# A change to a kernel

A Trainium2 kernel in Tile. Each change is traced through the code before it is run; then its result is given, and at the end why.

## The inputs

From the reference program:

~~~python
D_MODEL = 1024
BATCH = 1
SEQ = 512
DEPTH = 2
N_EVEN = (DEPTH + 1) // 2
N_ODD = DEPTH // 2
D_FF = 2816
EPS = 1e-6
RWKV_HEADS = 8
RWKV_HD = 64
RWKV_DIM = RWKV_HEADS * RWKV_HD
LORA_W = 64
LORA_A = 64
LORA_G = 128
RWKV_COLS = 3 * RWKV_DIM + LORA_W + LORA_A + LORA_G
RWKV_SPLITS = (RWKV_DIM, 2 * RWKV_DIM, 3 * RWKV_DIM, 3 * RWKV_DIM + LORA_W, 3 * RWKV_DIM + LORA_W + LORA_A)
LNX_EPS = 64e-5
MOBA_HEADS = 8
MOBA_HD = 64
MOBA_DIM = MOBA_HEADS * MOBA_HD
MOBA_BLOCK = 256
MOBA_TOPK = 3
Q_CHUNK = 16
MOBA_COLS = 3 * MOBA_DIM
EVEN_IN = RWKV_COLS + MOBA_COLS
EVEN_MIX = RWKV_DIM + MOBA_DIM
HG_HEADS = 8
HG_DK = 128
HG_DV = 128
HG_FDIM = HG_HEADS * HG_DK
HG_VDIM = HG_HEADS * HG_DV
HG_CHUNK = 64
ODD_IN = 2 * HG_FDIM + 2 * HG_VDIM
kernel_name = 'hybrid_rwkv7_moba_hgrn2_macaron'
_drawn_inputs = setup_inputs
def setup_inputs(seed: int = 0) -> dict:
    key = jax.random.key(seed)
    ks = jax.random.split(key, 32)
    f32 = jnp.float32
    nrm = lambda k, shape, scale: scale * jax.random.normal(k, shape, f32)
    D, F = D_MODEL, D_FF
    return {
        'x': jax.random.normal(ks[0], (BATCH, SEQ, D), f32),
        'norm_g': 1.0 + nrm(ks[1], (DEPTH, 3, D), 0.02),
        'ffn1_wg': nrm(ks[2], (DEPTH, D, F), D ** -0.5),
        'ffn1_wu': nrm(ks[3], (DEPTH, D, F), D ** -0.5),
        'ffn1_wd': nrm(ks[4], (DEPTH, F, D), F ** -0.5),
        'ffn2_wg': nrm(ks[5], (DEPTH, D, F), D ** -0.5),
        'ffn2_wu': nrm(ks[6], (DEPTH, D, F), D ** -0.5),
        'ffn2_wd': nrm(ks[7], (DEPTH, F, D), F ** -0.5),
        'ev_w_in': nrm(ks[8], (N_EVEN, D, EVEN_IN), D ** -0.5),
        'ev_w_out': nrm(ks[9], (N_EVEN, EVEN_MIX, D), EVEN_MIX ** -0.5),
        'rw_mu': jax.random.uniform(ks[10], (N_EVEN, RWKV_COLS), f32),
        'rw_w0': jax.random.uniform(ks[11], (N_EVEN, RWKV_DIM), f32, -5.0, 1.0),
        'rw_w2': nrm(ks[12], (N_EVEN, LORA_W, RWKV_DIM), 0.1),
        'rw_a0': nrm(ks[13], (N_EVEN, RWKV_DIM), 0.1),
        'rw_a2': nrm(ks[14], (N_EVEN, LORA_A, RWKV_DIM), LORA_A ** -0.5),
        'rw_g2': nrm(ks[15], (N_EVEN, LORA_G, RWKV_DIM), LORA_G ** -0.5),
        'rw_k_k': 0.85 + nrm(ks[16], (N_EVEN, RWKV_DIM), 0.05),
        'rw_k_a': 1.0 + nrm(ks[17], (N_EVEN, RWKV_DIM), 0.05),
        'rw_r_k': nrm(ks[18], (N_EVEN, RWKV_HEADS, RWKV_HD), 0.1),
        'rw_lnx_w': 1.0 + nrm(ks[19], (N_EVEN, RWKV_DIM), 0.02),
        'rw_lnx_b': nrm(ks[20], (N_EVEN, RWKV_DIM), 0.02),
        'od_w_in': nrm(ks[21], (N_ODD, D, ODD_IN), D ** -0.5),
        'od_w_out': nrm(ks[22], (N_ODD, HG_VDIM, D), HG_VDIM ** -0.5),
        'hg_norm_w': 1.0 + nrm(ks[23], (N_ODD, HG_VDIM), 0.02),
        'hg_lb_logits': nrm(ks[24], (DEPTH, HG_FDIM), 0.1),
        'final_g': 1.0 + nrm(ks[25], (D,), 0.02),
    }
def setup_inputs(seed=0):
    import zlib
    import numpy as np
    out = dict(_drawn_inputs(seed))
    spreads = {}
    factors = {'rw_a0': 3.291,
     'rw_k_k': 3.554,
     'rw_lnx_w': 5.854,
     'rw_lnx_b': 4.09,
     'hg_norm_w': 6.941,
     'final_g': 2.805}
    for name, (base, spread) in spreads.items():
        noise = np.random.default_rng([zlib.crc32(name.encode()), seed]).standard_normal(out[name].shape)
        drawn = base * np.exp(spread * noise) if base else spread * noise
        out[name] = __import__('jax').numpy.asarray(drawn.astype(out[name].dtype))
    for name, factor in factors.items():
        out[name] = (out[name] * factor).astype(out[name].dtype)
    return out
~~~

## The kernel

This version passes the check below. Parts that the changes do not touch are left out, as marked.

~~~python
from contextlib import ExitStack
import numpy as np
import concourse.bass as bass
import concourse.tile as tile
from concourse import mybir
F32 = mybir.dt.float32
F32R = mybir.dt.float32r
I32 = mybir.dt.int32
U8 = mybir.dt.uint8
AF = mybir.ActivationFunctionType
ALU = mybir.AluOpType
AX = mybir.AxisListType
PSUM = bass.MemoryType.PSUM
D = 1024
S = 512
KT = 8
FT = 22
N = 256
GRP = ((0, 4), (4, 8), (8, 12), (12, 16), (16, 19), (19, 22))
EXPM05 = 0.6065306597126334
EPS = 1e-6
LNX_EPS = 64e-5
AHEAD = 2
LOADS = 2
TICK = 2
BACK = 3.0
PAR = {}
_c = 0
for _n, _w in (("norm_g", 48), ("final_g", 8), ("rw_mu", 14), ("rw_w0", 4), ("rw_a0", 4),
               ("rw_k_k", 4), ("rw_k_a", 4), ("rw_r_k", 4), ("rw_lnx_w", 4), ("rw_lnx_b", 4),
               ("hg_norm_w", 8), ("hg_lb_logits", 16)):
    PAR[_n] = _c
    _c += _w
NPAR = _c
RLEV = (1, 2, 4, 8, 16, 32)
HLEV = (1, 2, 4, 8, 16, 32, 64)
CST = {}
_c = 0
for _n, _w in (("ident", 128), ("id64", 64), ("blk", 128), ("gmask", 128), ("reset", 128), ("dist", 512),
               ("sel", 2), ("ones", 1), ("qs", 4)):
    CST[_n] = (_c, _w)
    _c += _w
NCST = _c
NMR, NMH = 2 * len(RLEV), len(HLEV)
NMSK = NMR * 64 + NMH * 128
def _consts():
    p = np.arange(128)[:, None]
    c = np.arange(128)[None, :]
    c64 = c[:, :64]
    j = np.arange(512)[None, :] - 384
    s, t = p % 64, c % 64
    v = {"ident": p == c, "id64": s == c64, "blk": (p // 64) == (c // 64),
         "gmask": np.where(c < 64, s < t, s <= t), "reset": np.broadcast_to((c % 64) != 0, (128, 128)),
         "dist": np.where(p - j >= 0, p - j, 1e34), "sel": (p // 64) == np.arange(2)[None, :],
         "ones": p >= 0, "qs": -(2.0 ** (2 * np.arange(4)[None, :] + p // 64 + 1)) / 8}
    z = np.concatenate([np.asarray(v[n], np.float32) for n in CST], 1)
    m = []
    for b in RLEV:
        m.append(((s // (2 * b)) == (c64 // (2 * b))) & ((s // b) % 2 == 1) & ((c64 // b) % 2 == 0))
    for b in RLEV:
        m.append(((s // (2 * b)) == (c64 // (2 * b))) & ((s // b) % 2 == 0) & ((c64 // b) % 2 == 1))
    for b in HLEV:
        m.append(((p // (2 * b)) == (c // (2 * b))) & ((p // b) % 2 == 0) & ((c // b) % 2 == 1))
    return z, np.concatenate([np.asarray(x, np.float32) for x in m], 1)
class Clock:
    def __init__(self):
        self.free = {"pe": 0.0, "dve": 0.0, "act": 0.0, "pool": 0.0}
        self.chain, self.last = 0.0, None
    def start(self, t):
        self.chain, self.last = t, None
    def op(self, eng, cost):
        t = max(self.free[eng], self.chain + (0.0 if eng == self.last else 0.15))
        self.free[eng] = self.chain = t + cost
        self.last = eng
def _size(ap):
    n = 1
    for x in ap.shape[1:]:
        n *= x
    return n
class Eng:
    def __init__(self, eng, name, clock):
        self.eng, self.name, self.clock = eng, name, clock
    def __getattr__(self, attr):
        f = getattr(self.eng, attr)
        name, clock = self.name, self.clock
        def call(*args, **kw):
            n = _size(args[0])
            if name == "pe":
                w, x = args[1], args[2]
                m = _size(w)
                if kw.get("is_transpose") or attr == "transpose":
                    cost = 0.109
                elif w.dtype == F32R:
                    cost = max(_size(x) / 2400, 0.00084 * m) + 0.002
                else:
                    cost = 2 * max(2 * _size(x) / 2400, 0.00084 * m)
            elif name == "dve":
                r = {"reciprocal": 6.4, "tensor_copy": 0.6, "tensor_scalar": 0.7, "memset": 1.0}.get(attr, 1.045)
                cost = 0.065 + n * r / 1000
            elif name == "act":
                cost = 0.1 + n * 0.85 / 1000
            else:
                cost = 0.1 + n * 2.2 / 1000
            clock.op(name, cost)
            return f(*args, **kw)
        return call
class Task:
    def __init__(self, name, gen, deps, clock):
        self.name, self.gen, self.deps, self.ready, self.done = name, gen, deps, clock, False
class Stream:
    pass
class K:
    def __init__(self, tc, ctx, a):
        self.tc, self.a = tc, a
        nc = self.nc = tc.nc
        self.clk = Clock()
        self.pe = Eng(nc.tensor, "pe", self.clk)
        self.v = Eng(nc.vector, "dve", self.clk)
        self.s = Eng(nc.scalar, "act", self.clk)
        self.g = Eng(nc.gpsimd, "pool", self.clk)
        self.mm = self.pe.matmul
        self.n = 0
        self.tasks, self.named, self.marks = [], {}, {}
        self.pending = None
        self.ticks = 0
        self.cp = ctx.enter_context(tc.tile_pool(name="const", bufs=1))
        self.wp = ctx.enter_context(tc.tile_pool(name="wts", bufs=1))
        self.hp = ctx.enter_context(tc.tile_pool(name="act", bufs=1))
        self.ppm = ctx.enter_context(tc.tile_pool(name="pmm", bufs=3, space=PSUM))
        self.ppx = ctx.enter_context(tc.tile_pool(name="pmx", bufs=5, space=PSUM))
        self.st = []
        for i in range(2):
            st = Stream()
            st.i = i
            st.x = self.t(self.cp, [128, KT, N], F32, f"x{i}", 1)
            st.acc = None
            st.hready = 0.0
            self.st.append(st)
        self.par = self.t(self.cp, [128, NPAR], F32, "par", 1)
        self.cst = self.t(self.cp, [128, NCST], F32, "cst", 1)
        self.msk = self.t(self.cp, [128, NMSK], U8, "msk", 1)
        for i in range(4):
            nc.sync.dma_start(self.st[0].x[:, 2 * i:2 * i + 2], a["x"][0][:, 2 * i:2 * i + 2])
        nc.sync.dma_start(self.par, a["par"])
        nc.sync.dma_start(self.cst, a["cst"])
        self.ident, self.id64, self.blk = self.c("ident"), self.c("id64"), self.c("blk")
        self.gmask, self.sel, self.ones = self.c("gmask"), self.c("sel"), self.c("ones")
    def late_consts(self):
        nc = self.nc
        nc.sync.dma_start(self.st[1].x, self.a["x"][1])
        for i in range(0, NMSK, 1024):
            n = min(1024, NMSK - i)
            m = self.t(self.wp, [128, n], F32, "wr", 1 + LOADS)
            nc.sync.dma_start(m, self.a["msk"][:, i:i + n])
            nc.gpsimd.tensor_copy(self.msk[:, i:i + n], m)
    def t(self, pool, shape, dtype, tag, bufs):
        self.n += 1
        return pool.tile(shape, dtype, tag=tag, name=f"{tag}_{self.n}", bufs=bufs)
    def bank(self, *shape):
        return self.t(self.ppx, [128, *shape], F32, "b", 5)
    def mbank(self, *shape):
        return self.t(self.ppm, [128, *shape], F32, "m", 3)
    def c(self, name):
        o, w = CST[name]
        return self.cst[:, o:o + w]
    def p(self, name, i, n=1):
        o = PAR[name] + i
        return self.par[:, o:o + n]
    def rmask(self, i):
        return self.msk[:, i * 64:i * 64 + 64].unsqueeze(1).to_broadcast([128, 4, 64])
    def hmask(self, i):
        o = NMR * 64 + i * 128
        return self.msk[:, o:o + 128].unsqueeze(1).to_broadcast([128, 4, 128])
    def spawn(self, name, gen, deps=()):
        t = Task(name, gen, [self.named[d] for d in deps], 0.0)
        self.named[name] = t
        self.tasks.append(t)
        return t
    def step(self, t):
        self.clk.start(t.ready)
        try:
            next(t.gen)
            t.ready = self.clk.chain
        except StopIteration:
            t.ready = self.clk.chain
            t.done = True
            self.tasks.remove(t)
    def eligible(self):
        r = []
        for t in self.tasks:
            if all(d.done for d in t.deps):
                if t.deps:
                    t.ready = max([t.ready] + [d.ready for d in t.deps])
                    t.deps = []
                r.append(t)
        return r
    def fill(self, until, most=1):
        clk = self.clk
        while most:
            most -= 1
            now = max(clk.free["pe"], until)
            if clk.free["dve"] > now + BACK or clk.free["act"] > now + BACK:
                return
            for t in self.eligible():
                if t.ready <= now:
                    self.step(t)
                    break
            else:
                return
    def need(self, name):
        t = self.named[name]
        while not t.done:
            r = self.eligible()
            assert r, (name, [x.name for x in self.tasks])
            self.step(min(r, key=lambda x: x.ready))
    def flush(self, between=None):
        gen, t = self.pending or (None, 0.0)
        self.pending = None
        while gen:
            self.clk.start(t)
            gen = next(gen, True) is None and gen
            t = self.clk.chain
            if between:
                between()
                between = None
        if between:
            between()
    def run(self, jobs):
        units = [j for j in jobs if j[0] == "job"]
        raws, ws = [], []
        def load(n):
            while len(raws) < min(n, len(units)):
                _, src, shape, _, _ = units[len(raws)]
                raw = self.t(self.wp, [128, *shape], F32, "wr", 1 + LOADS)
                self.nc.sync.dma_start(raw, src)
                raws.append(raw)
        def split_hi(n):
            load(n + 1 + LOADS)
            hi = self.t(self.wp, list(raws[n].shape), F32R, "wh", AHEAD + 1)
            self.clk.start(0.0)
            self.s.copy(hi, raws[n])
            return hi, self.clk.chain
        def split_lo(n, hi, t):
            self.clk.start(t)
            raw = raws[n]
            raws[n] = None
            lo = self.t(self.wp, list(raw.shape), F32R, "wl", AHEAD + 1)
            self.v.tensor_tensor(lo, raw, hi.bitcast(F32), op=ALU.subtract)
            ws.append((hi, lo, self.clk.chain))
        for i in range(min(AHEAD, len(units))):
            split_lo(i, *split_hi(i))
        ui = 0
        for j in jobs:
            if j[0] == "job":
                n = ui + AHEAD
                if n < len(units):
                    h = split_hi(n)
                    self.flush(lambda: split_lo(n, *h))
                else:
                    self.flush()
                hi, lo, t = ws[ui]
                ws[ui] = None
                ui += 1
                t = max(t, j[4]())
                self.fill(t)
                self.clk.start(t)
                ev = j[3]((hi, lo))
                if ev:
                    self.pending = ev(), self.clk.chain
            elif j[0] == "call":
                self.flush()
                j[1]()
            elif j[0] == "need":
                self.need(j[1])
        self.flush()
    def split(self, hi, lo, src):
        self.s.copy(hi, src)
        self.v.tensor_tensor(lo, src, hi.bitcast(F32), op=ALU.subtract)
    def mm3(self, out, w, x, first, last):
        self.mm(out, w[0], x[0], start=first, stop=False)
        self.mm(out, w[0], x[1], start=False, stop=False)
        self.mm(out, w[1], x[0], start=False, stop=last)
        self.ticks += 1
        if self.ticks % TICK == 0:
            c = self.clk.chain, self.clk.last
            self.fill(0.0)
            self.clk.chain, self.clk.last = c
    def rsqrt(self, x, w, tag="rqy"):
        v = self.v
        i = self.t(self.hp, [128, w], I32, "rqi", 4)
        y = self.t(self.hp, [128, w], F32, tag, 4)
        z = self.t(self.hp, [128, w], F32, "rqz", 4)
        v.tensor_single_scalar(i, x.bitcast(I32), 1, op=ALU.logical_shift_right)
        v.tensor_scalar(y.bitcast(I32), i, -1.0, float(0x5f3759df), op0=ALU.mult, op1=ALU.add)
        for _ in range(3):
            v.tensor_tensor(z, x, y, op=ALU.mult)
            v.scalar_tensor_tensor(z, z, -0.5, y, op0=ALU.mult, op1=ALU.mult)
            v.scalar_tensor_tensor(y, z, 1.5, y, op0=ALU.add, op1=ALU.mult)
        return y
    def squares(self, st, i):
        q = self.t(self.hp, [128, 2, N], F32, "tmp", 2)
        self.s.activation(q, st.x[:, 2 * i:2 * i + 2], AF.Square)
        if i == 0:
            st.acc = self.t(self.hp, [128, N], F32, "acc", 2)
            self.v.tensor_tensor(st.acc, q[:, 0], q[:, 1], op=ALU.add)
        else:
            for j in range(2):
                self.v.tensor_tensor(st.acc, st.acc, q[:, j], op=ALU.add)
    def planes(self, st):
        return tuple(self.t(self.hp, [128, KT, N], F32R, f"{n}{st.i}", 1) for n in ("hh", "hl"))
    def scaled(self, st, gi, i):
        if i == 0:
            st.h = self.planes(st)
        for k in (2 * i, 2 * i + 1):
            g = self.p("norm_g", gi * 8 + k)
            self.s.activation(st.h[0][:, k], st.x[:, k], AF.Copy, scale=g)
            self.v.scalar_tensor_tensor(st.h[1][:, k], st.x[:, k], g, st.h[0][:, k].bitcast(F32),
                                        op0=ALU.mult, op1=ALU.subtract)
        if i < 2:
            st.hready = self.clk.chain
    def rstd(self, st):
        ss = self.bank(2)
        for j in range(2):
            self.mm(ss[:, j:j + 1], st.acc[:, j * 128:(j + 1) * 128], self.ones, start=True, stop=True)
        ms = self.t(self.hp, [128, 2], F32, "ms2", 2)
        self.v.tensor_scalar(ms, ss, 1.0 / D, EPS, op0=ALU.mult, op1=ALU.add)
        st.r = self.rsqrt(ms, 2, f"r{st.i}")
        yield
        bc = self.bank(2, 128)
        for j in range(2):
            self.mm(bc[:, j], st.r[:, j:j + 1].to_broadcast([128, 128]), self.ident, start=True, stop=True)
        st.bc = self.t(self.hp, [128, N], F32, f"bc{st.i}", 1)
        self.s.copy(st.bc, bc.rearrange("p a b -> p (a b)"))
    def norm(self, st, name, last=False):
        def go():
            t = self.clk.chain
            self.spawn(name, self.final(st) if last else self.rstd(st)).ready = t
        return [("call", go)]
    def bc2(self, st):
        return st.bc.unsqueeze(1).to_broadcast([128, 2, N])
    def first(self, st):
        for i in range(4):
            self.scaled(st, 0, i)
            self.squares(st, i)
            yield
        yield from self.rstd(st)
    def final(self, st):
        yield from self.rstd(st)
        for i in range(4):
            f = self.t(self.hp, [128, 2, N], F32, "tmp", 2)
            for k in range(2):
                self.v.scalar_tensor_tensor(f[:, k], st.x[:, 2 * i + k], self.p("final_g", 2 * i + k), st.bc,
                                            op0=ALU.mult, op1=ALU.mult)
            self.nc.sync.dma_start(self.a["out"][st.i][:, 2 * i:2 * i + 2], f)
    def ffn(self, st, l, which, norm, nxt, then):
        a = self.a
        jobs = []
        gu, wd = a[f"f{which}gu"][l], a[f"f{which}d"][l]
        env = {}
        def gate(f):
            def go(w):
                env["o"] = o = self.mbank(2, N)
                for k in range(KT):
                    self.mm3(o[:, 0], (w[0][:, k], w[1][:, k]), (st.h[0][:, k], st.h[1][:, k]), k == 0, k == KT - 1)
            return go
        def up(f):
            def go(w):
                o = env["o"]
                for k in range(KT):
                    self.mm3(o[:, 1], (w[0][:, k], w[1][:, k]), (st.h[0][:, k], st.h[1][:, k]), k == 0, k == KT - 1)
                def ev():
                    self.v.tensor_tensor(o, o, self.bc2(st), op=ALU.mult)
                    u = self.t(self.hp, [128, N], F32, "tu", 2)
                    self.s.activation(u, o[:, 0], AF.Tanh, scale=0.5)
                    yield
                    self.v.scalar_tensor_tensor(u, u, 1.0, o[:, 0], op0=ALU.add, op1=ALU.mult)
                    self.v.scalar_tensor_tensor(u, u, 0.5, o[:, 1], op0=ALU.mult, op1=ALU.mult)
                    hl = env[f] = (self.t(self.hp, [128, N], F32R, "ah", 6), self.t(self.hp, [128, N], F32R, "al", 6))
                    self.split(*hl, u)
                return ev
            return go
        def down(i, f0, f1):
            def go(w):
                m = f1 - f0
                o = self.mbank(2, N)
                for d in range(2):
                    for j in range(m):
                        self.mm3(o[:, d], (w[0][:, d, j], w[1][:, d, j]), env[f0 + j], j == 0, j == m - 1)
                def ev():
                    xs = st.x[:, 2 * i:2 * i + 2]
                    self.v.scalar_tensor_tensor(xs, o, 0.5, xs, op0=ALU.mult, op1=ALU.add)
                    yield
                    if f1 == FT:
                        if nxt is not None:
                            self.scaled(st, nxt, i)
                        self.squares(st, i)
                return ev
            return go
        def hr():
            return st.hready
        def r0():
            return 0.0
        def gus(f):
            for s, fn in ((0, gate), (1, up)):
                jobs.append(("job", gu[f, s].rearrange("p (k c) -> p k c", k=KT), (KT, 128), fn(f), hr))
                if f == 0 and s == 1:
                    jobs.append(("need", norm))
        nf = 0
        for gi, (f0, f1) in enumerate(GRP):
            upto = FT if gi >= len(GRP) - 2 else f1 + 1
            while nf < upto:
                gus(nf)
                nf += 1
            m = f1 - f0
            for i in range(4):
                src = wd[i][:, 2 * f0 * 128:2 * f1 * 128].rearrange("p (d k c) -> p d k c", d=2, k=m)
                jobs.append(("job", src, (2, m, 128), down(i, f0, f1), r0))
        return jobs + self.norm(st, then, nxt is None)
    def out_proj(self, st, wo, need, nxt, then):
        jobs = [("need", need)]
        env = {}
        def go(d):
            def f(w):
# ... lines 424 to 430 left out
                def ev():
                    xs = st.x[:, d - 1:d + 1]
                    self.v.tensor_tensor(xs, o, xs, op=ALU.add)
                    yield
                    self.squares(st, d // 2)
                return ev
            return f
        for d in range(KT):
            jobs.append(("job", wo[d].rearrange("p (k c) -> p k c", k=KT), (KT, 128), go(d), lambda: 0.0))
        jobs.append(("call", lambda: [self.scaled(st, nxt, i) for i in range(4)]))
        return jobs + self.norm(st, then)
    def block(self, st, w, o):
        for k in range(KT):
            self.mm3(o, (w[0][:, k], w[1][:, k]), (st.h[0][:, k], st.h[1][:, k]), k == 0, k == KT - 1)
    def rows(self, st, srcs, evac):
        jobs = []
# ... lines 447 to 456 left out
                def ev():
                    for j in range(2):
                        evac(j, env["o"][j])
                        yield
                return ev if u == 3 else None
            return f
        for u in range(4):
            jobs.append(("job", srcs[u].rearrange("p (k c) -> p k c", k=2), (2, 512), go(u), lambda: st.hready))
        return jobs
    def setup0(self, pool):
        v, nc = self.v, self.nc
        a = self.a
        self.wa2 = self.t(pool, [128, 512], F32, "wa2", 1)
        nc.sync.dma_start(self.wa2, a["wa2"])
        self.g2 = self.t(pool, [128, 512], F32, "g2", 1)
        nc.sync.dma_start(self.g2, a["g2"])
        d = self.t(pool, [128, 14 + 16], F32, "der0", 1)
        self.clk.start(0.0)
        v.tensor_scalar(d[:, 0:14], self.p("rw_mu", 0, 14), -1.0, 1.0, op0=ALU.mult, op1=ALU.add)
        v.tensor_single_scalar(d[:, 14:18], self.p("rw_w0", 0, 4), 0.5, op=ALU.mult)
        v.tensor_single_scalar(d[:, 18:22], self.p("rw_a0", 0, 4), 0.5, op=ALU.mult)
        v.tensor_single_scalar(d[:, 22:26], self.p("rw_k_a", 0, 4), 0.5, op=ALU.mult)
        v.tensor_single_scalar(d[:, 26:30], self.p("rw_k_a", 0, 4), -0.5, op=ALU.mult)
        self.der0 = d
        self.Kt = self.t(pool, [128, 4, S], F32, "Kt", 1)
        self.V = self.t(pool, [128, 4, 512], F32, "V", 1)
        self.S0 = self.t(pool, [128, 4, 64], F32, "S0", 2)
        self.g.memset(self.S0, 0.0)
        self.carry = self.t(pool, [128, 14], F32, "carry", 2)
        self.g.memset(self.carry, 0.0)
        self.pool = pool
    def proj0(self, st, norm):
        a, half = self.a, st.i
        env = {}
        jobs = []
        def begin():
            pool = self.pool
            st.P = {c: self.t(pool, [128, 4, N], F32, "P" + c, 1) for c in "rkv"}
            st.P["lr"] = self.t(pool, [128, N], F32, "Plr", 1)
            st.P["g"] = self.t(pool, [128, N], F32, "Pg", 1)
            st.Q = self.t(pool, [128, 4, N], F32, "Q", 1)
            env["carry"] = self.t(pool, [128, 14], F32, "carry", 2)
        def go(b):
            def f(w):
                o = self.mbank(N)
                self.block(st, w, o)
                def ev():
# ... lines 504 to 514 left out
                    elif b < 18:
                        self.v.scalar_tensor_tensor(st.Q[:, b - 14], o, self.c("qs")[:, b - 14:b - 13], st.bc,
                                                    op0=ALU.mult, op1=ALU.mult)
                    else:
# ... lines 519 to 521 left out
            return f
        jobs.append(("call", begin))
        bl = lambda bs: [("job", a["ev_in"][b].rearrange("p (k c) -> p k c", k=KT), (KT, 128), go(b),
                          lambda: st.hready) for b in bs]
        jobs += bl([12]) + [("need", norm)] + bl([13, 4, 5, 6, 7, 0, 1, 2, 3, 8, 9, 10, 11])
        def mix():
            self.carry = env["carry"]
            st.y = self.planes(st)
            self.rwkv(st)
        jobs2 = bl(range(14, 22))
        vj = self.rows(st, a["ev_v"], lambda j, o: self.s.activation(self.V[:, half * 2 + j], o, AF.Copy,
                                                                   scale=st.r[:, j:j + 1]))
        jobs += vj + jobs2
        jobs.append(("call", mix))
        jobs.append(("call", lambda: self.spawn(f"moba{half}", self.moba(st))))
        return jobs
    def moba(self, st):
        pool, v, s, mm, half = self.pool, self.v, self.s, self.mm, st.i
        for qi in range(2):
            i = half * 2 + qi
            nk = (i + 1) * 128
            o0 = CST["dist"][0]
            dist = self.cst[:, o0 + 384 - 128 * i:o0 + 512]
            for pr in range(4):
                PTs = []
                for e in range(2):
# ... lines 548 to 552 left out
                    sm = self.t(pool, [128, 4], F32, "mst", 4)
                    v.tensor_tensor_reduce(pe, sb, dist, op0=ALU.add, op1=ALU.min, scale=2.0 ** -(hd + 1),
                                           scalar=3e38, accum_out=sm[:, 0:1])
                    s.activation(pe, pe, AF.Exp, scale=-1.0, bias=sm[:, 0:1], accum_out=sm[:, 1:2])
# ... lines 557 to 560 left out
                    for j in range(i + 1):
                        self.pe.transpose(pt[:, j], pe[:, j * 128:(j + 1) * 128], self.ident)
                    ps = self.t(pool, [128, i + 1, 128], F32, "mpt", 2)
                    s.copy(ps, pt)
# ... lines 565 to 575 left out
    def rwkv(self, st):
        h = st.i
        for q in (2 * h, 2 * h + 1):
            env = {}
            c0, c1 = 2 * q, 2 * q + 1
            self.spawn(f"fe{q}", self.rw_front(st, q, env), ([f"prep{c0 - 1}"] if q else []) + ([f"tail{q - 2}"] if q > 1 else []))
            for c in (c0, c1):
                self.spawn(f"prep{c}", self.rw_prep(st, c, env),
                           [f"fe{q}"] + ([f"prep{c - 1}"] if c else []) + ([f"chain{c - 2}"] if c > 1 else []))
                self.spawn(f"inv{c}", self.rw_inv(env, c), [f"prep{c}"])
                self.spawn(f"chain{c}", self.rw_chain(env, c), [f"inv{c}"] + ([f"chain{c - 1}"] if c else []))
            self.spawn(f"tail{q}", self.rw_tail(st, q, env), [f"chain{c1}"])
    def rw_front(self, st, q, env):
        pool, v, s, mm = self.pool, self.v, self.s, self.mm
# ... lines 590 to 592 left out
        def q4(tag, bufs=1):
            return self.t(pool, [128, 4, 128], F32, tag, bufs)
        def small(out, lhs, rhs):
            for p in range(4):
                mm(out[:, p], lhs(p), rhs, start=True, stop=True)
        lr, sg = P["lr"][:, sl], P["g"][:, sl]
        s.activation(lr[0:64], lr[0:64], AF.Tanh)
        s.activation(sg, sg, AF.Tanh, scale=0.5)
        v.tensor_scalar(sg, sg, 0.5, 0.5, op0=ALU.mult, op1=ALU.add)
        env["kk"] = kk = sq = q4("kk")
# ... lines 603 to 605 left out
        zw = self.bank(4, 128)
        small(zw, lambda p: self.wa2[0:64, p * 128:(p + 1) * 128], lr[0:64])
        L = q4("L")
        for p in range(4):
            s.activation(L[:, p], zw[:, p], AF.Tanh, scale=0.5, bias=der[:, 14 + p:15 + p])
        za = self.bank(4, 128)
        small(za, lambda p: self.wa2[64:128, p * 128:(p + 1) * 128], lr[64:128])
        at = q4("at")
        for p in range(4):
            s.activation(at[:, p], za[:, p], AF.Tanh, scale=0.5, bias=der[:, 18 + p:19 + p])
        ss = self.bank(8)
        for p in range(4):
            mm(ss[:, 2 * p:2 * p + 2], sq[:, p], self.sel, start=True, stop=True)
        ms = self.t(pool, [128, 8], F32, "kms", 4)
        v.tensor_scalar(ms, ss, 1e-24, None, op0=ALU.max)
        rn = self.rsqrt(ms, 8)
        v.tensor_scalar(L, L, -0.5 * EXPM05, -0.5 * EXPM05, op0=ALU.mult, op1=ALU.add)
        for p in range(4):
            v.tensor_tensor_scan(L[:, p], self.c("reset"), L[:, p], 0.0, op0=ALU.mult, op1=ALU.add)
        yield
        bc = self.bank(4, 128)
# ... lines 627 to 643 left out
    def bcast(self, bc, rn):
        for p in range(4):
            for e in range(2):
                self.mm(bc[64 * e:64 * e + 64, p], rn[:, 2 * p + e:2 * p + e + 1].to_broadcast([128, 64]), self.ident,
                        start=True, stop=True)
    def rw_prep(self, st, c, env):
        pool, v, s, mm = self.pool, self.v, self.s, self.mm
        cs = slice((c % 4) * 64, (c % 4) * 64 + 64)
        qs = slice((c % 2) * 64, (c % 2) * 64 + 64)
        P, E1, E2, kk, b = st.P, env["E1"], env["E2"], env["kk"], env["b"]
        ci = c % 2
        z = env[ci] = {}
        def p4(tag, w=64, bufs=1):
            return self.t(pool, [128, 4, w], F32, tag, bufs)
        AR = z["AR"] = self.t(pool, [128, 4, 2, 64], F32, "AR", 2)
        BK = self.t(pool, [128, 4, 2, 64], F32, "BK", 1)
        v.scalar_tensor_tensor(AR[:, :, 0], kk[:, :, qs], -1.0, E1[:, :, ci, 0:64], op0=ALU.mult, op1=ALU.mult)
        v.tensor_tensor(AR[:, :, 1], P["r"][:, :, cs], E1[:, :, ci, 1:65], op=ALU.mult)
        for e in range(2):
            h = slice(64 * e, 64 * e + 64)
            v.tensor_tensor(BK[h, :, e], b[h, :, qs], E2[h, :, qs], op=ALU.mult)
            v.tensor_tensor(BK[h, :, 1 - e], P["k"][h, :, cs], E2[h, :, qs], op=ALU.mult)
        z["EL"] = p4("EL", 1, 2)
        v.tensor_copy(z["EL"], E1[:, :, ci, 64:65])
        yield
        vb = self.bank(4, 128)
        for p in range(4):
            self.pe.transpose(vb[0:64, p], P["v"][:, p, cs], self.ident)
        SV = z["SV"] = [p4(f"SV{e}", 64, 2) for e in range(2)]
        s.copy(SV[0][64:128], vb[0:64, :, 0:64])
# ... lines 674 to 676 left out
        for e in range(2):
# ... lines 678 to 681 left out
            for G, i in ((Ga, 0), (Gr, 1)):
                v.tensor_tensor(G[:, e], gb[:, :, i],
                                self.gmask[:, i * 64:i * 64 + 64].unsqueeze(1).to_broadcast([128, 4, 64]),
                                op=ALU.mult)
        tb = self.bank(4, 128)
        for p in range(4):
            self.pe.transpose(tb[:, p], BK[:, p], self.ident)
        BKt = z["BKt"] = p4("BKt", 128, 2)
        s.copy(BKt, tb)
        X, Xt = z["X"], z["Xt"] = p4("X", 64, 2), p4("Xt", 64, 2)
        idb = self.id64.unsqueeze(1).to_broadcast([128, 4, 64])
        s.copy(X, idb)
        s.copy(Xt, idb)
# ... lines 695 to 702 left out
        for p in range(4):
            for e in range(2):
                h = slice(64 * e, 64 * e + 64)
                mm(ab[h, p], Ga[h, e, p], self.id64[h], start=True, stop=True)
        v.copy_predicated(X, self.rmask(0), ab)
        for e in range(2):
            h = slice(64 * e, 64 * e + 64)
            v.copy_predicated(Xt[h], self.rmask(len(RLEV))[h], Ga[h, e])
    def rw_inv(self, env, c):
        pool, v, s, mm = self.pool, self.v, self.s, self.mm
# ... lines 713 to 715 left out
        for lv in range(1, len(RLEV)):
# ... lines 717 to 719 left out
            Z = self.t(pool, [128, 4, 64], F32, "Z", 2)
# ... lines 721 to 723 left out
            for p, e, h in he:
                mm(wt[h, p], Z[h, p], Xt[h, p], start=True, stop=True)
            if lv < len(RLEV) - 1:
                wb = self.bank(4, 64)
                for p, e, h in he:
                    mm(wb[h, p], Xt[h, p], Z[h, p], start=True, stop=True)
                v.copy_predicated(X, self.rmask(lv), wb)
            v.copy_predicated(Xt, self.rmask(len(RLEV) + lv), wt)
            yield
    def rw_chain(self, env, c):
# ... lines 734 to 741 left out
        U = self.t(pool, [128, 4, 64], F32, "U", 1)
# ... lines 743 to 765 left out
    def rw_tail(self, st, q, env):
        pool, v, s, mm = self.pool, self.v, self.s, self.mm
        yq = env["yq"]
        P = st.P
        sl = slice((q % 2) * 128, (q % 2) * 128 + 128)
        mb = self.bank(4, 128)
        mm(mb, self.blk, yq, start=True, stop=True)
        v.scalar_tensor_tensor(yq, mb, -1.0 / 64, yq, op0=ALU.mult, op1=ALU.add)
        sq, rk = P["r"][:, :, sl], P["k"][:, :, sl]
# ... lines 775 to 779 left out
        for p in range(4):
            mm(ss[:, 2 * p:2 * p + 2], sq[:, p], self.sel, start=True, stop=True)
        ms = self.t(pool, [128, 8], F32, "kms", 4)
        v.tensor_scalar(ms, ss, 1.0 / 64, LNX_EPS, op0=ALU.mult, op1=ALU.add)
        rn = self.rsqrt(ms, 8)
        bb = self.bank(4, 128)
        mm(bb, self.blk, rk, start=True, stop=True)
        v.tensor_tensor(rk, bb, P["v"][:, :, sl], op=ALU.mult)
        yield
# ... lines 789 to 800 left out
    def setup1(self, pool):
# ... lines 802 to 819 left out
        self.pool = pool
    def proj1(self, st, norm):
        a = self.a
        env = {}
        jobs = []
        def begin():
            st.R = {c: self.t(self.pool, [128, 8, N], F32, "R" + c, 1) for c in "qfkg"}
            st.RV = self.t(self.pool, [128, 2, 1024], F32, "RV", 1)
        def go(b):
            def f(w):
# ... lines 830 to 836 left out
                def ev():
# ... lines 838 to 843 left out
                    if b < 16:
                        th = self.t(self.hp, [128, 2, N], F32, "tmp", 2)
                        s.activation(th, o, AF.Tanh, scale=0.5)
                        for i in range(2):
                            c = j + i
# ... lines 849 to 852 left out
                    else:
                        s.activation(R["g"][:, j:j + 2], o, AF.Tanh, scale=0.5)
                return ev
            return f
        jobs.append(("call", begin))
        bl = lambda bs: [("job", a["od_in"][b].rearrange("p (k c) -> p k c", k=KT), (KT, 128), go(b),
                          lambda: st.hready) for b in bs]
        jobs += bl([8, 9]) + [("need", norm)] + bl(list(range(10, 16)) + list(range(8)))
        def lv():
            st.y = self.planes(st)
            for q in (2 * st.i, 2 * st.i + 1):
                e = {}
                self.spawn(f"lv{q}", self.hg_levels(st, q, e), [f"lv{q - 1}"] if q % 2 else [])
                self.spawn(f"hout{q}", self.hg_out(st, q, e), [f"lv{q}"] + ([f"hout{q - 1}"] if q else []))
        for gx in range(2):
            jobs += self.rows(st, a["od_v"][gx],
                              lambda j, o, gx=gx: self.s.activation(st.RV[:, j, gx * 512:(gx + 1) * 512], o, AF.Copy,
                                                                    scale=st.r[:, j:j + 1]))
        jobs += bl(range(16, 24))
        jobs.append(("call", lv))
        return jobs
    def hg_levels(self, st, q, env):
# ... lines 875 to 880 left out
        def score(hb):
            bk = self.bank(4, 128)
            for j in range(4):
                mm(bk[:, j], kk[:, hb * 4 + j], qq[:, hb * 4 + j], start=True, stop=True)
            return bk
        for hb in range(2):
            hs = slice(hb * 4, hb * 4 + 4)
            bk = score(hb)
            v.tensor_tensor(sc[:, hs], bk, self.ident.unsqueeze(1).to_broadcast([128, 4, 128]), op=ALU.mult)
            v.tensor_tensor(qq[:, hs], qq[:, hs], ff[:, hs], op=ALU.mult)
            yield
        for i, w in enumerate(HLEV):
            nb = 128 // (2 * w)
            def halves(x, hs):
                z = x[:, hs].rearrange("p h (m s t) -> p h m s t", s=2, t=w)
                return z[:, :, :, 0], z[:, :, :, 1]
# ... lines 897 to 913 left out
    def hg_out(self, st, q, env):
# ... lines 915 to 922 left out
        for hb in range(2):
            hs = slice(hb * 4, hb * 4 + 4)
            kb = self.bank(4, 128)
            for j in range(4):
                self.pe.transpose(kb[:, j], ke[:, hb * 4 + j], self.ident)
            kt = self.t(pool, [128, 4, 128], F32, "kt", 2)
            s.copy(kt, kb)
# ... lines 930 to 933 left out
                mm(ob[:, j], H0[:, h], qe[:, h], start=False, stop=True)
            s.copy(ot[:, hs], ob)
            s.activation(sq[:, hs], ot[:, hs], AF.Square)
            yield
            nb = self.bank(4, 128)
            for j in range(4):
                h = hb * 4 + j
                mm(nb[:, j], kt[:, j], vt[:, h * 128:(h + 1) * 128], start=True, stop=True)
            v.tensor_tensor(H1[:, hs], H0[:, hs], tot[:, hs].to_broadcast([128, 4, 128]), op=ALU.mult)
            v.tensor_tensor(H1[:, hs], nb, H1[:, hs], op=ALU.add)
            yield
        self.H0 = H1
        ss = self.bank(8)
        for h in range(8):
            mm(ss[:, h:h + 1], sq[:, h], self.ones, start=True, stop=True)
        ms = self.t(pool, [128, 8], F32, "kms", 4)
        v.tensor_scalar(ms, ss, 1.0 / 128, EPS, op0=ALU.mult, op1=ALU.add)
        rn = self.rsqrt(ms, 8)
        gt = sq
        v.tensor_scalar(gt, st.R["g"][:, :, sl], 0.5, 0.5, op0=ALU.mult, op1=ALU.add)
        yield
        for hb in range(2):
            bc = self.bank(4, 128)
            for j in range(4):
                h = hb * 4 + j
                mm(bc[:, j], rn[:, h:h + 1].to_broadcast([128, 128]), self.ident, start=True, stop=True)
            for j in range(4):
                h = hb * 4 + j
                v.scalar_tensor_tensor(ot[:, h], ot[:, h], self.p("hg_norm_w", h), bc[:, j],
                                       op0=ALU.mult, op1=ALU.mult)
            hs = slice(hb * 4, hb * 4 + 4)
            v.tensor_tensor(ot[:, hs], ot[:, hs], gt[:, hs], op=ALU.mult)
            self.split(st.y[0][:, hs, sl], st.y[1][:, hs, sl], ot[:, hs])
            yield
def _cut(jobs, n):
    at = [i for i, j in enumerate(jobs) if j[0] == "job"]
    i = at[n]
    return jobs[:i], jobs[i:]
def build(tc, a):
    with ExitStack() as ctx:
        k = K(tc, ctx, a)
        ctx.enter_context(tc.manual_schedule())
        A, B = k.st
        k.spawn("nA0", k.first(A))
        k.need("nA0")
        k.late_consts()
        p0 = tc.tile_pool(name="m0", bufs=1)
        p1 = tc.tile_pool(name="m1", bufs=1)
        call = lambda f: [("call", f)]
        st = {}
        for s, n in ((A, "A"), (B, "B")):
            t1, t3 = ("tail1", "hout1") if s is A else ("tail3", "hout3")
            st[n + "1"] = k.ffn(s, 0, 1, f"n{n}0", 1, f"n{n}1")
            st[n + "p"] = k.proj0(s, f"n{n}1")
            st[n + "o"] = k.out_proj(s, a["ev_out"], t1, 2, f"n{n}2")
            st[n + "2"] = k.ffn(s, 0, 2, f"n{n}2", 3, f"n{n}3")
            st[n + "3"] = k.ffn(s, 1, 1, f"n{n}3", 4, f"n{n}4")
            st[n + "q"] = k.proj1(s, f"n{n}4")
            st[n + "u"] = k.out_proj(s, a["od_out"], t3, 5, f"n{n}5")
            st[n + "4"] = k.ffn(s, 1, 2, f"n{n}5", None, f"n{n}6")
        bpa, bpb = _cut(st["Bp"], -8)
        a4a, a4b = _cut(st["A4"], 4)
        a4b, a4c = _cut(a4b, -8)
        jobs = call(lambda: k.spawn("nB0", k.first(B))) + st["A1"]
        jobs += call(lambda: k.setup0(p0.__enter__())) + st["Ap"]
        jobs += st["B1"]
        jobs += [("need", "tail1"), ("need", "moba0")] + bpa
        jobs += st["Ao"] + bpb + st["A2"]
        jobs += st["A3"]
        jobs += [("need", "moba1")] + st["Bo"] + call(lambda: p0.__exit__(None, None, None))
        jobs += call(lambda: k.setup1(p1.__enter__())) + st["Aq"]
        jobs += st["B2"] + st["B3"]
        jobs += st["Au"] + a4a + st["Bq"]
        jobs += a4b + st["Bu"] + a4c + st["B4"]
        jobs += [("need", "nB6"), ("need", "nA6")]
        jobs += call(lambda: p1.__exit__(None, None, None))
        k.run(jobs)
def _tiles(w):
    k, c = w.shape
    return np.ascontiguousarray(w.reshape(k // 128, 128, c // 128, 128).transpose(2, 1, 0, 3)
                                .reshape(c // 128, 128, k))
def _down(w):
    t = w.reshape(FT, 128, 4, 2, 128).transpose(2, 1, 3, 0, 4)
    return np.ascontiguousarray(np.concatenate([t[:, :, :, f0:f1].reshape(4, 128, -1) for f0, f1 in GRP], 2))
def _rows(w):
    return np.ascontiguousarray(w.reshape(4, 2, 128, 512).transpose(0, 2, 1, 3).reshape(4, 128, 1024))
def _cols(v):
    return np.ascontiguousarray(v.reshape(-1, 128).T)
def prep(i):
    i = {k: np.asarray(v) for k, v in i.items()}
    o = {"x": np.ascontiguousarray(i["x"][0].reshape(2, N, KT, 128).transpose(0, 3, 2, 1))}
    for f in (1, 2):
        o[f"f{f}gu"] = np.stack([np.stack([_tiles(i[f"ffn{f}_wg"][l]), _tiles(i[f"ffn{f}_wu"][l])], 1)
                                 for l in range(2)])
        o[f"f{f}d"] = np.stack([_down(i[f"ffn{f}_wd"][l]) for l in range(2)])
    ev, od = i["ev_w_in"][0], i["od_w_in"][0]
    o["ev_in"] = _tiles(ev[:, :2816])
    o["ev_v"] = _rows(ev[:, 2816:])
    o["od_in"] = _tiles(np.concatenate([od[:, :2048], od[:, 3072:]], 1))
    o["od_v"] = np.stack([_rows(od[:, 2048:2560]), _rows(od[:, 2560:3072])])
    o["ev_out"] = _tiles(i["ev_w_out"][0])
    o["od_out"] = _tiles(i["od_w_out"][0])
    o["wa2"] = np.concatenate([i["rw_w2"][0], i["rw_a2"][0]], 0)
    o["g2"] = np.ascontiguousarray(i["rw_g2"][0])
    o["par"] = np.ascontiguousarray(np.concatenate([_cols(i[n]) for n in PAR], 1))
    o["cst"], o["msk"] = _consts()
    return o
ORDER = ("x", "f1gu", "f1d", "f2gu", "f2d", "ev_in", "ev_v", "od_in", "od_v", "ev_out", "od_out", "wa2",
         "g2", "par", "cst", "msk")
def kernel(**inputs):
    import concourse.bacc as bacc
    from concourse.bass_utils import run_bass_kernel_spmd
    h = prep(inputs)
    nc = bacc.Bacc("TRN2", target_bir_lowering=False, num_devices=1)
    a, arrays = {}, {}
    for n in ORDER:
        arrays[f"in_{n}"] = h[n]
        a[n] = nc.dram_tensor(f"in_{n}", h[n].shape, mybir.dt.from_np(h[n].dtype),
                              kind="ExternalInput").ap()
    a["out"] = nc.dram_tensor("out_t", (2, 128, KT, N), F32, kind="ExternalOutput").ap()
# ... lines 1054 to 1058 left out
~~~

## The check

Each version is built for the chip and then run in the instruction-level simulator with its race detector on. The run must end, and the outputs must be finite and agree with the reference within bounds. A version can fail by a data race, a semaphore race, a deadlock, NaN or inf, wrong values, a read of memory that it has not written, or a refusal by the build. The simulator fills memory that was never written with NaN and refuses most reads of bytes that still belong to an earlier tile. Tile gives a tile its slot at its first write; tiles of one tag take their slots in the order in which the code first writes them, while other ready work may be reordered; a deadlock over slots is found when the kernel is built.

## Change 1, to the kernel above

~~~diff
--- before.py
+++ after.py
@@ -36,8 +36,8 @@
 HLEV = (1, 2, 4, 8, 16, 32, 64)
 CST = {}
 _c = 0
-for _n, _w in (("ident", 128), ("id64", 64), ("blk", 128), ("gmask", 128), ("reset", 128), ("dist", 512),
-               ("sel", 2), ("ones", 1), ("qs", 4)):
+for _n, _w in (("ident", 128), ("id64", 64), ("blk", 128), ("gmask", 128), ("reset", 128), ("sel", 2),
+               ("ones", 1), ("qs", 4), ("dist", 512)):
     CST[_n] = (_c, _w)
     _c += _w
 NCST = _c
@@ -139,20 +139,24 @@
         self.par = self.t(self.cp, [128, NPAR], F32, "par", 1)
         self.cst = self.t(self.cp, [128, NCST], F32, "cst", 1)
         self.msk = self.t(self.cp, [128, NMSK], U8, "msk", 1)
-        for i in range(4):
-            nc.sync.dma_start(self.st[0].x[:, 2 * i:2 * i + 2], a["x"][0][:, 2 * i:2 * i + 2])
+        nc.sync.dma_start(self.st[0].x[:, 0:2], a["x"][0][:, 0:2])
         nc.sync.dma_start(self.par, a["par"])
-        nc.sync.dma_start(self.cst, a["cst"])
+        warm = self.t(self.cp, [128, 1], F32, "warm", 1)
+        self.g.memset(warm, 0.0)
+        self.s.activation(warm, warm, AF.Tanh)
         self.ident, self.id64, self.blk = self.c("ident"), self.c("id64"), self.c("blk")
         self.gmask, self.sel, self.ones = self.c("gmask"), self.c("sel"), self.c("ones")
-    def late_consts(self):
-        nc = self.nc
-        nc.sync.dma_start(self.st[1].x, self.a["x"][1])
-        for i in range(0, NMSK, 1024):
-            n = min(1024, NMSK - i)
-            m = self.t(self.wp, [128, n], F32, "wr", 1 + LOADS)
-            nc.sync.dma_start(m, self.a["msk"][:, i:i + n])
-            nc.gpsimd.tensor_copy(self.msk[:, i:i + n], m)
+    def loads(self):
+        nc, a = self.nc, self.a
+        nc.sync.dma_start(self.st[1].x, a["x"][1])
+        n = CST["dist"][0]
+        nc.sync.dma_start(self.cst[:, n:], a["cst"][:, n:])
+    def masks(self):
+        for i in range(0, NMSK, 512):
+            n = min(512, NMSK - i)
+            m = self.t(self.hp, [128, n], F32, "tmp", 2)
+            self.nc.sync.dma_start(m, self.a["msk"][:, i:i + n])
+            self.g.tensor_copy(self.msk[:, i:i + n], m)
     def t(self, pool, shape, dtype, tag, bufs):
         self.n += 1
         return pool.tile(shape, dtype, tag=tag, name=f"{tag}_{self.n}", bufs=bufs)
@@ -247,8 +251,20 @@
             lo = self.t(self.wp, list(raw.shape), F32R, "wl", AHEAD + 1)
             self.v.tensor_tensor(lo, raw, hi.bitcast(F32), op=ALU.subtract)
             ws.append((hi, lo, self.clk.chain))
-        for i in range(min(AHEAD, len(units))):
-            split_lo(i, *split_hi(i))
+        A, xa, nc = self.st[0], self.a["x"][0], self.nc
+        load(1)
+        for i in range(1, 4):
+            nc.sync.dma_start(A.x[:, 2 * i:2 * i + 2], xa[:, 2 * i:2 * i + 2])
+        load(2)
+        n = CST["dist"][0]
+        nc.sync.dma_start(self.cst[:, 0:n], self.a["cst"][:, 0:n])
+        self.scaled(A, 0, 0)
+        split_lo(0, *split_hi(0))
+        for i in range(1, 4):
+            self.scaled(A, 0, i)
+        split_lo(1, *split_hi(1))
+        for i in range(4):
+            self.squares(A, i)
         ui = 0
         for j in jobs:
             if j[0] == "job":
@@ -342,8 +358,6 @@
         for i in range(4):
             self.scaled(st, 0, i)
             self.squares(st, i)
-            yield
-        yield from self.rstd(st)
     def final(self, st):
         yield from self.rstd(st)
         for i in range(4):
@@ -974,9 +988,6 @@
         k = K(tc, ctx, a)
         ctx.enter_context(tc.manual_schedule())
         A, B = k.st
-        k.spawn("nA0", k.first(A))
-        k.need("nA0")
-        k.late_consts()
         p0 = tc.tile_pool(name="m0", bufs=1)
         p1 = tc.tile_pool(name="m1", bufs=1)
         call = lambda f: [("call", f)]
@@ -994,7 +1005,10 @@
         bpa, bpb = _cut(st["Bp"], -8)
         a4a, a4b = _cut(st["A4"], 4)
         a4b, a4c = _cut(a4b, -8)
-        jobs = call(lambda: k.spawn("nB0", k.first(B))) + st["A1"]
+        j0, j1 = _cut(st["A1"], 3)
+        j1, j2 = _cut(j1, 12)
+        jobs = k.norm(A, "nA0") + j0 + call(k.loads) + j1 + call(k.masks) + call(lambda: k.first(B))
+        jobs += k.norm(B, "nB0") + j2
         jobs += call(lambda: k.setup0(p0.__enter__())) + st["Ap"]
         jobs += st["B1"]
         jobs += [("need", "tail1"), ("need", "moba0")] + bpa
~~~

### Trace

1. Hunks in order.
- `CST`: `dist` moves last. Offsets become ident 0, id64 128, blk 192, gmask 320, reset 448, sel 576, ones 578, qs 579, dist 583; `NCST` stays 1095.
- `__init__`: keeps the DMA of `x0[:, 0:2]` and `par`. Drops the other three x DMAs and the `cst` DMA. Adds tile `warm` [128,1] with a GpSimd memset and a ScalarE Tanh.
- `late_consts` becomes `loads` (`x1`, `cst[:, 583:]`) and `masks` (staging in pool `hp`, tag "tmp", 512 columns per trip, instead of tag "wr").
- `run` prologue: interleaves `load`, x DMAs, `cst[:, 0:583]`, `scaled(A)`, `split_hi/lo` 0 and 1, `squares(A)`. Tags wr, wh, wl, hh0, hl0, tmp, acc.
- `first` loses its yields and `rstd`; it is now a plain function.
- `build`: drops the nA0 spawn and `late_consts`; cuts `A1` and inserts `norm`, `loads`, `masks`, `first(B)`.

2. Layout of `cst`. Does host data follow the new order? `z = np.concatenate([... v[n] ... for n in CST], 1)` iterates the dict in insertion order, so it does. `moba` uses `o0 = CST["dist"][0]` and slices `o0 + 384 - 128 * i:o0 + 512`: i=0 gives 967:1095, i=3 gives 583:1095, both inside 1095. The two DMAs cover 0:583 and 583:1095, disjoint and complete. `qs` at 579:583 lies in the first part.

3. First readers of `cst`. `ones` and `ident` are read in `rstd(A)`. That generator is spawned by `k.norm(A, "nA0")`, the first entry of the job loop, which comes after the prologue's `dma_start(self.cst[:, 0:n], ...)`. The prologue's `scaled` reads only `par`, loaded in `__init__`. `dist` is read in `moba`, spawned at the end of `st["Ap"]`, long after `call(k.loads)`. The partial DMAs have 128 partitions and contiguous rows of 2332 and 2048 bytes, at element-aligned starts.

4. `warm`. The memset writes 0.0 before the Tanh reads it; tanh(0)=0. The tile is SBUF, so GpSimd may write it. The two instructions are emitted before `tc.manual_schedule()`, in the same place where the DMAs into `par` are traced, and the dependency is a read after write on one tile. Nothing reads `warm` later. The ScalarE neighbour is `activation(..., AF.Copy, scale=g)`; the Trainium skill, "ScalarE: Activation LUTs", lists copy as present in every table set and says a compiler pass inserts any needed load.

5. Tag "wr" (3 slots) in the prologue. `load(1)` issues raw0 and `load(2)` raw1. `split_hi(0)` calls `load(0+1+2)=load(3)`, giving raw2; slots are full. `split_lo(0)` is the last reader of raw0. `split_hi(1)` calls `load(4)`; raw3 needs raw0's slot. Can that wait close a cycle? raw0's readers are the ScalarE copy and the VectorE subtract, both emitted earlier. Ahead of them on those engines stand the warm Tanh and `scaled(A,0,0)`, which need `x0[:, 0:2]` and `par`, issued first on the sync queue. The x DMAs 1..3 and the `cst` DMA precede raw2 and raw3 on that queue and wait on no slot. So raw3's wait ends. `ws` holds entries 0 and 1 when the loop starts with `n = 0 + AHEAD = 2`.

6. A's planes and sum of squares. `scaled(A,0,0)` allocates `hh0`/`hl0` and writes k=0,1. Trips i=1..3 write k=2..7, each after the x DMA of those columns. `squares(A,0..3)` takes four "tmp" tiles on 2 slots, each read by VectorE before the next-but-one is written, and builds `A.acc`. `hready` is a clock estimate only and is set in `scaled`.

7. The cuts. `A1` starts: gate0, up0, need nA0, gate1, up1. `_cut(..., 3)` splits at the fourth job, up1, so j0 = gate0, up0, need, gate1. Does a `call` between gate1 and up1 break the PSUM tile? `call` runs `flush()`, which finishes any pending `ev`; `loads` emits two DMAs only. `env["o"]` stays valid. `need("nA0")` finds the name spawned earlier. up0's `ev` reads `bc2(st)` and is a generator first advanced at gate1's flush, after the need, so `A.bc` is written. For gi=0, `upto = 5`, so up1..up4 make 7 jobs, downs 0..3 make 11, gate5 is the 12th (index 11). j1 ends at gate5; j2 begins with up5.

8. Between gate5 and up5: `masks`, `first(B)`, `norm(B)`. The open accumulator sits in pool `pmm` tag "m"; `rstd(B)` uses `self.bank`, pool `pmx`. These are separate live tiles in separate banks, so no `start=True` from `rstd` clears gate5's bits. Up5's own `start=True` in the shared bank clears bits only; the Trainium skill, "PSUM — Partial Sum Buffer", says the data stays, and gate5's group is complete.

9. `masks` by hand. NMSK = 12·64 + 7·128 = 1664. Trips: 0:512, 512:1024, 1024:1536, 1536:1664 (n=128). A [128,512] fp32 tile is 2048 bytes, equal to [128,2,256], so "tmp" does not grow, and bufs=2 matches the other uses. m0 and m1 take slots whose earlier tiles (squares of A) are fully read. m2's DMA waits for m0's release, which needs the GpSimd copy of m0, which needs only m0's DMA. Does the blocked sync queue form a cycle? The GpSimd queue holds only the earlier memset. `rstd(A)` is done and holds no "tmp". The wait resolves. The `msk` writes are disjoint uint8 ranges; readers `rmask`/`hmask` belong to tasks spawned in `Ap` and later.

10. `first(B)`. It has no yield, so the lambda executes it at once. It reads `x1`, whose DMA `loads` traced 12 jobs earlier. `planes(B)` uses tags hh1/hl1. `squares(B,0)` needs m2's slot, freed by a GpSimd copy that depends on no later ScalarE work. It allocates the second "acc" slot; A's first acc was last read in `rstd(A)`. Later `squares(A,0)` in the f1==FT downs takes that first slot, already free. B's acc is read by `rstd(B)`. If A's third allocation were blocked it would need B's reader, but only two are live.

11. Removed waits. The old `need("nA0")` before `run` is replaced by the need inside `ffn`. nB0 is now `rstd(B)` alone, spawned after `B.acc` exists; `B1` holds `("need", "nB0")` after its up0. B's gate0 reads `B.h`, now always written beforehand. Tags r0/r1 (4 slots), bc0/bc1, rqi, rqz and ms2 rotate as short-lived tiles, each written and read within one generator step, except `st.r`, read in the second step. `k.first` is no longer spawned anywhere, so no `next` meets a non-generator.

12. Space and omissions. Growth is the padded `warm` tile, 32 bytes per partition at most by its shape and padding; "wr" stays at 4096 bytes from the weight tiles. The total cannot be formed because setup1, moba, rw_* and others are partly left out; those lines are unchanged and their readers of `cst` and `msk` are traced after the new writes.

13. Weighing. No read precedes its write, no slot cycle appears, and the arithmetic is the same. The riskiest new access is the reuse of "tmp" by `masks` on the sync queue, closed by `self.g.tensor_copy(self.msk[:, i:i + n], m)`, which depends only on its own DMA. Next is the split `cst` load, closed by its place before the first job. The version should pass.

Verdict before the run: it passes the check (chance of passing: 88 in 100).

### Result

The version passed the check.

## Why change 1 passed

A near version read memory that it had not written, or went out of bounds:

~~~text
RuntimeError: Attempt to read data for sbuf tensor cst_4_73 (id: 9) accessed memory that's uninitialized
~~~

From that version to this one:

~~~diff
--- before.py
+++ after.py
@@ -37,6 +37,6 @@
 CST = {}
 _c = 0
-for _n, _w in (("ident", 128), ("id64", 64), ("blk", 128), ("gmask", 128), ("reset", 128), ("dist", 512),
-               ("sel", 2), ("ones", 1), ("qs", 4)):
+for _n, _w in (("ident", 128), ("id64", 64), ("blk", 128), ("gmask", 128), ("reset", 128), ("sel", 2),
+               ("ones", 1), ("qs", 4), ("dist", 512)):
     CST[_n] = (_c, _w)
     _c += _w
@@ -142,10 +142,14 @@
         nc.sync.dma_start(self.st[0].x[:, 0:2], a["x"][0][:, 0:2])
         nc.sync.dma_start(self.par, a["par"])
+        warm = self.t(self.cp, [128, 1], F32, "warm", 1)
+        self.g.memset(warm, 0.0)
+        self.s.activation(warm, warm, AF.Tanh)
         self.ident, self.id64, self.blk = self.c("ident"), self.c("id64"), self.c("blk")
         self.gmask, self.sel, self.ones = self.c("gmask"), self.c("sel"), self.c("ones")
     def loads(self):
         nc, a = self.nc, self.a
-        nc.sync.dma_start(self.cst, a["cst"])
         nc.sync.dma_start(self.st[1].x, a["x"][1])
+        n = CST["dist"][0]
+        nc.sync.dma_start(self.cst[:, n:], a["cst"][:, n:])
     def masks(self):
         for i in range(0, NMSK, 512):
@@ -226,5 +230,5 @@
         if between:
             between()
-    def run(self, jobs, start):
+    def run(self, jobs):
         units = [j for j in jobs if j[0] == "job"]
         raws, ws = [], []
@@ -248,11 +252,18 @@
             self.v.tensor_tensor(lo, raw, hi.bitcast(F32), op=ALU.subtract)
             ws.append((hi, lo, self.clk.chain))
+        A, xa, nc = self.st[0], self.a["x"][0], self.nc
         load(1)
         for i in range(1, 4):
-            self.nc.sync.dma_start(self.st[0].x[:, 2 * i:2 * i + 2], self.a["x"][0][:, 2 * i:2 * i + 2])
-        load(1 + LOADS)
-        start()
-        for i in range(min(AHEAD, len(units))):
-            split_lo(i, *split_hi(i))
+            nc.sync.dma_start(A.x[:, 2 * i:2 * i + 2], xa[:, 2 * i:2 * i + 2])
+        load(2)
+        n = CST["dist"][0]
+        nc.sync.dma_start(self.cst[:, 0:n], self.a["cst"][:, 0:n])
+        self.scaled(A, 0, 0)
+        split_lo(0, *split_hi(0))
+        for i in range(1, 4):
+            self.scaled(A, 0, i)
+        split_lo(1, *split_hi(1))
+        for i in range(4):
+            self.squares(A, i)
         ui = 0
         for j in jobs:
@@ -1011,5 +1022,5 @@
         jobs += [("need", "nB6"), ("need", "nA6")]
         jobs += call(lambda: p1.__exit__(None, None, None))
-        k.run(jobs, lambda: k.first(A))
+        k.run(jobs)
 def _tiles(w):
     k, c = w.shape
~~~

The fragile place is the first read of `cst`. `jobs = k.norm(A, "nA0") + j0 + call(k.loads)` puts `("need", "nA0")` inside `j0`. So `rstd(A)` emits its matmuls on `self.ones` and `self.ident` before `loads` is called.

The rule comes from the message: here a read of bytes never written is refused. The order comes from the code.

The line that keeps it right is the prologue's `nc.sync.dma_start(self.cst[:, 0:n], self.a["cst"][:, 0:n])`, emitted before any job. With `dist` last, n = 583, so `ident` (0:128) and `ones` (578) lie inside it. Only `dist` (583:1095) is left to `loads`; its printed reader is `moba`, spawned at the end of `Ap`.

In the near version the only printed load was `nc.sync.dma_start(self.cst, a["cst"])` inside `loads`, which follows `j0`. The message names `cst_4_73` as uninitialized but no instruction. The reader is likely the `self.ones` matmul in `rstd(A)`. In the kernel before the change, the whole `cst` load in `__init__` protected that same matmul.

The reorder of `CST` is needed too. Under the old order the split point would be 576 and `ones` would sit at 1090, in the late part (not run). The simulator pass settles nothing about the chip.

The trace in hindsight. Step 3 decided it, with the offsets of step 2: `cst[:, 0:583]` is loaded before `rstd(A)`. Step 13 ranked "tmp" riskiest, but the near run failed on `cst`, its second choice.

Step 11 is false: "bc0/bc1 ... each written and read within one generator step, except `st.r`". `st.bc` has 1 slot per stream and is read through `bc2(st)` by all 22 `up` evacuations of an `ffn`. `st.r` is also read later, as `scale=st.r[:, j:j + 1]`. Neither affects the outcome.

Step 12 rested on left-out lines for space and for the readers of `cst` and `msk`. The pass settles that the build found room and no slot cycle in "wr", "tmp" or "acc".

To carry over. When a constant tile's load is delayed or split, find the first emitted reader of each column range, including generators pulled forward by a `need`, and check that the DMA covering those columns is emitted before it.
